# A change to a kernel

A Trainium2 kernel in Tile. Each change is traced through the code before it is run; then its result is given, and at the end why.

## The inputs

From the reference program:

~~~python
D_MODEL = 1024
BATCH = 1
SEQ = 512
DEPTH = 2
HEAD_DIM = 64
N_HEADS_A = D_MODEL // (2 * HEAD_DIM)
N_HEADS_B = D_MODEL // (2 * HEAD_DIM)
N_KV_B = N_HEADS_B // 4
N_HEADS_C = D_MODEL // HEAD_DIM
WINDOW_B = 128
DILATION_PAIRS = ((128, 1), (512, 4), (2048, 16))
BLOCK = 128
D_FF = 4 * D_MODEL
EPS = 1e-6
EVEN_IN_WIDTH = 3 * N_HEADS_A * HEAD_DIM + N_HEADS_B * HEAD_DIM + 2 * N_KV_B * HEAD_DIM
EVEN_MIX_WIDTH = (N_HEADS_A + N_HEADS_B) * HEAD_DIM
ODD_IN_WIDTH = 3 * N_HEADS_C * HEAD_DIM + N_HEADS_C
ODD_MIX_WIDTH = N_HEADS_C * HEAD_DIM
kernel_name = "hybrid_dilated_swa_sink_fox_sqrelu"
_drawn_inputs = setup_inputs
def setup_inputs(seed: int = 0) -> dict:
    key = jax.random.key(seed)
    ks = jax.random.split(key, 18)
    n_even = (DEPTH + 1) // 2
    n_odd = DEPTH // 2
    d = D_MODEL
    def nrm(k, shape, fan_in):
        return jax.random.normal(k, shape, jnp.float32) * fan_in ** -0.5
    def gain(k, shape):
        return 1.0 + 0.02 * jax.random.normal(k, shape, jnp.float32)
    return {
        "x": jax.random.normal(ks[0], (BATCH, SEQ, d), jnp.float32),
        "g_mix": gain(ks[1], (DEPTH, d)),
        "g_mlp": gain(ks[2], (DEPTH, d)),
        "w_in_even": nrm(ks[3], (n_even, d, EVEN_IN_WIDTH), d),
        "a_q_gain": gain(ks[4], (n_even, HEAD_DIM)),
        "a_k_gain": gain(ks[5], (n_even, HEAD_DIM)),
        "b_q_gain": gain(ks[6], (n_even, HEAD_DIM)),
        "b_k_gain": gain(ks[7], (n_even, HEAD_DIM)),
        "b_sinks": 0.5 * jax.random.normal(ks[8], (n_even, N_HEADS_B), jnp.float32),
        "w_out_even": nrm(ks[9], (n_even, EVEN_MIX_WIDTH, d), EVEN_MIX_WIDTH),
        "w_in_odd": nrm(ks[10], (n_odd, d, ODD_IN_WIDTH), d),
        "b_forget": jax.random.uniform(ks[11], (n_odd, N_HEADS_C), jnp.float32, 2.0, 6.0),
        "c_q_gain": gain(ks[12], (n_odd, HEAD_DIM)),
        "c_k_gain": gain(ks[13], (n_odd, HEAD_DIM)),
        "w_out_odd": nrm(ks[14], (n_odd, ODD_MIX_WIDTH, d), ODD_MIX_WIDTH),
        "w_up": nrm(ks[15], (DEPTH, d, D_FF), d),
        "w_down": nrm(ks[16], (DEPTH, D_FF, d), D_FF),
    }
def setup_inputs(seed=0):
    import zlib
    import numpy as np
    out = dict(_drawn_inputs(seed))
    spreads = {}
    factors = {'g_mix': 4.632,
     'a_q_gain': 8.0,
     'a_k_gain': 8.0,
     'b_q_gain': 8.0,
     'b_k_gain': 8.0,
     'c_q_gain': 8.0,
     'c_k_gain': 8.0,
     'b_sinks': 64.0}
    for name, (base, spread) in spreads.items():
        noise = np.random.default_rng([zlib.crc32(name.encode()), seed]).standard_normal(out[name].shape)
        drawn = base * np.exp(spread * noise) if base else spread * noise
        out[name] = __import__('jax').numpy.asarray(drawn.astype(out[name].dtype))
    for name, factor in factors.items():
        out[name] = (out[name] * factor).astype(out[name].dtype)
    return out
~~~

## The kernel

This version passes the check below. Parts that the changes do not touch are left out, as marked.

~~~python
# ... lines 1 to 4 stand in the diff
from concourse import mybir
from concourse.masks import make_identity
F32 = mybir.dt.float32
F32R = mybir.dt.float32r
BF16 = mybir.dt.bfloat16
I32 = mybir.dt.int32
AF = mybir.ActivationFunctionType
OP = mybir.AluOpType
AX = mybir.AxisListType
PSUM = bass.MemoryType.PSUM
P = 128
S = 512
D = 1024
DC = D // P
NT = S // P
FF = 4096
HD = 64
EPS = 1e-6
BIG = 1e30
HA = 8
HC = 16
RAW = 4
NHI = 7
NLO = 7
PAT_OP = (('pool', 'pool'), ('pool', 'dve'), ('pool', 'dve'), ('act', 'pool'))
SQ = (4, 4, 5, 5, 6, 6, 7, 7, 10)
R = 6
PAT_START = (('act', 'dve'), ('act', 'dve'))
WARM = 24
# ... lines 34 to 39 stand in the diff
XL = ((0, 0, 256), (0, 256, 512), (1, 0, 512), (1, 0, 0))
SQP = 5
SENG_W = 'vvvv'
FIN15 = (0, 0, 1, 3, 5)
REST = 11
UNP = True
LD1 = 6
PRE0 = 3
LS = 2
FIN = (0, 0, 1, 1, 2)
FIND = (0, 3, 7, 12, 17)
SCALE = (12, 14, 16, 18)
FIN12 = (0, 5)
RPL = 22
SC3 = (1, 3, 5, 7)
STATS = 3
# ... lines 56 to 62 stand in the diff
YLO = 'dve'
SSQ = "vector"
def trunk(ctx, tc, x, g_mix, g_mlp, w_in_even, a_q_gain, a_k_gain, b_q_gain, b_k_gain, b_sinks,
          w_out_even, w_in_odd, b_forget, c_q_gain, c_k_gain, w_out_odd, w_up, w_down, out):
    nc = tc.nc
    slopes = (2.0 ** (-8.0 * np.arange(1, 17) / 16)).astype(np.float32)
    consts = ctx.enter_context(tc.tile_pool(name="consts", bufs=1))
    small = ctx.enter_context(tc.tile_pool(name="small", bufs=2))
    act = ctx.enter_context(tc.tile_pool(name="act", bufs=14))
    wp = ctx.enter_context(tc.tile_pool(name="wp", bufs=3))
    ps = ctx.enter_context(tc.tile_pool(name="ps", bufs=1, space=PSUM))
    dram = ctx.enter_context(tc.tile_pool(name="dram", bufs=1, space=bass.MemoryType.DRAM))
    def bank(tag, name):
        return ps.tile([P, 512], F32, tag=tag, bufs=BANKS[tag], name=name)
    def slot(name):
        return act.tile([P, 2, 512], F32R, tag="act", name=name)
    def acc_slot(name):
        return act.tile([P, 2, 512], F32, tag="acc", bufs=4, name=name)
    ident = consts.tile([P, P], F32, name="ident")
    make_identity(nc, ident)
    identb = consts.tile([P, P], BF16, name="identb")
    nc.vector.tensor_copy(identb, ident)
    ones = consts.tile([P, P], F32, name="ones")
    nc.vector.memset(ones, 1.0)
    warm = consts.tile([P, 1], F32, name="warm")
    nc.scalar.activation(warm, ones[:, :1], AF.Exp)
    gcol = consts.tile([P, 40], F32, name="gcol")
    gg = consts.tile([P, 3], F32, name="gg")
    nsink = consts.tile([P, HA], F32, name="nsink")
    bfor = consts.tile([P, HC], F32, name="bfor")
    maskb = consts.tile([P, P], BF16, name="maskb")
    nc.gpsimd.memset(maskb, 0.0)
    nc.gpsimd.affine_select(out=maskb, in_=maskb, pattern=[[-1, P]], compare_op=OP.is_ge, fill=-BIG,
                            base=0, channel_multiplier=1)
    xsp = dram.tile([DC // 2, P, 2, 512], F32, name="xsp")
# ... lines 98 to 103 stand in the diff
        y, t1 = (small.tile([P, NT * 8], F32, tag=f"rsq{i}", name="rsq")[:, :NT * n]
                 .rearrange("p (t h) -> p t h", h=n) for i in range(2))
        b = small.tile([P, NT * 8], I32, tag="rsqb", name="rsqb")[:, :NT * n].rearrange("p (t h) -> p t h", h=n)
        nc.vector.tensor_scalar(b, v.bitcast(I32), 1, None, op0=OP.logical_shift_right)
        nc.vector.tensor_scalar(y.bitcast(I32), b, -1.0, float(0x5f3759df), op0=OP.mult, op1=OP.add)
        for k in range(3):
            nc.vector.scalar_tensor_tensor(t1, v, -0.5, y, op0=OP.mult, op1=OP.mult)
            nc.vector.tensor_mul(t1, t1, y)
            nc.vector.scalar_tensor_tensor(dst if k == 2 else y, t1, 1.5, y, op0=OP.add, op1=OP.mult)
    def col_stats(ms):
        v = small.tile([P, NT], F32, tag="msv", name="msv")
        nc.vector.tensor_scalar(v, ms, 1.0 / D, EPS, op0=OP.mult, op1=OP.add)
        nc.vector.tensor_scalar_mul(ecol, v, EPS)
        rsqrt_small(rcol.unsqueeze(2), v.unsqueeze(2))
    def in_order(m):
        if cnt["start"]:
            tc.keep_in_program_order(m)
    def split(dst_h, dst_l, src, eng, lo="dve"):
        if eng == "act":
            in_order(nc.scalar.copy(dst_h, src))
        elif eng == "pool":
            nc.gpsimd.tensor_scalar(dst_h, src, 1.0, 1.0, op0=OP.mult, op1=OP.mult)
        else:
            nc.vector.tensor_copy(dst_h, src)
        in_order((nc.gpsimd if lo == "pool" else nc.vector).tensor_sub(dst_l, src, dst_h.bitcast(F32)))
    def scale_split(dst_h, dst_l, src, g):
        in_order(nc.scalar.activation(dst_h, src, AF.Copy, scale=g))
        in_order(nc.vector.scalar_tensor_tensor(dst_l, src, g, dst_h.bitcast(F32), op0=OP.mult, op1=OP.subtract))
    def mm3(o, wh, wl, xh, xl, start, stop, pin=False, more=False):
        m = nc.tensor.matmul(o, wh, xh, start=start, stop=False, skip_group_check=more)
        if pin:
            tc.keep_in_program_order(m)
        nc.tensor.matmul(o, wl, xh, start=False, stop=False, skip_group_check=more)
        nc.tensor.matmul(o, wh, xl, start=False, stop=stop, skip_group_check=more)
    def parts(src, eng):
# ... lines 139 to 144 left out
        raw = wp.tile([P, kw, w], F32, tag="wraw", bufs=RAW, name="wraw")
# ... lines 146 to 155 left out
    def layer_attention(li, hT, w_in, w_out, stats=None):
        with ExitStack() as c2:
            ap = c2.enter_context(tc.tile_pool(name=f"att{li}", bufs=1, reuse_waits="tile"))
            if li == 0:
                dist = ap.tile([P, 512], mybir.dt.float16, tag="dist", name="dist")
                lt = ap.tile([P, 512], F32, tag="lt", name="lt")
                lb = ap.tile([P, 256], BF16, tag="lb", name="lb")
            vset = [ap.tile([P, NT, 4, P], F32R, tag=f"v{i}", name=f"v{i}") for i in range(2)]
            p3 = ap.tile([P, 2, 512], F32R, tag="PT3", name="PT3")
            nc.gpsimd.memset(p3[:, :, 256:384].bitcast(F32), 0.0)
            def project(cols, use, pat=PAT_ATT, ahead=False):
                n = sum(b - a for a, b in cols)
                outs = [bank("pA", f"pj{t}") for t in range(NT)]
                pairs = 0
                kw = 4 if n == 256 else 2
                w = 1024 // kw if n <= 512 and n in (256, 512) else n
                for k0 in range(0, DC, kw):
                    srcs, o = [], 0
                    for a, b in cols:
                        srcs.append((0, o, w_in[k0 * P:(k0 + kw) * P, a:b]))
                        o += b - a
                    ws = load_w(srcs, w, kw, pat)
                    if ahead:
                        yield 0
                    last = k0 + kw == DC
                    for m in range(NT if last else kw):
                        for k, t in ([(k0 + kk, m) for kk in range(kw)] if last else [(k0 + m, t) for t in range(NT)]):
                            kk = k - k0
                            o = outs[t][:, :n]
                            ts = slice(t * P, (t + 1) * P)
                            xh, xl = hT[k][:, 0, ts], hT[k][:, 1, ts]
                            hi, lo = ws[kk]
                            nc.tensor.matmul(o, xh, hi[:, :n], start=k == 0, stop=False)
                            nc.tensor.matmul(o, xh, lo[:, :n], start=False, stop=False)
                            nc.tensor.matmul(o, xl, hi[:, :n], start=False, stop=k == DC - 1)
                            pairs += 1
                            if pairs % GRAIN == 0:
# ... lines 193 to 216 stand in the diff
                for t in range(NT):
                    nc.tensor.transpose(pt[:, t * P:(t + 1) * P], qk[t // 2][:, t % 2, off:off + P], ident)
                return pt
            def prep_q(qk, off):
                pt = head_T(qk, off)
                both = act.tile([P, 2, 512], F32R, tag="acc", bufs=4, name="qs")
                nc.scalar.copy(both[:, 0], pt)
                nc.vector.tensor_sub(both[:, 1], pt, both[:, 0].bitcast(F32))
                q = ap.tile([P, 2, 512], F32R, tag="Q", bufs=2, name="Q")
                for h in range(2):
                    r = slice(h * HD, (h + 1) * HD)
                    r2 = slice((1 - h) * HD, (2 - h) * HD)
                    nc.sync.dma_start(q[r, h].bitcast(F32), both[r, 0].bitcast(F32))
                    nc.sync.dma_start(q[r2, h].bitcast(F32), both[r, 1].bitcast(F32))
                return q
            def prep_k(qk, off, g):
                pt = head_T(qk, off)
                both = act.tile([P, 2, 512], F32R, tag="acc", bufs=4, name="ks")
                scale_split(both[:, 0], both[:, 1], pt, g)
                ks = []
                for h in range(2):
                    k = ap.tile([P, 2, 512], F32R, tag="K", bufs=3, name="K")
                    r = slice(h * HD, (h + 1) * HD)
                    for r2 in (r, slice((1 - h) * HD, (2 - h) * HD)):
                        nc.sync.dma_start(k[r2].bitcast(F32), both[r].bitcast(F32))
                    ks.append(k)
                return ks
            def prep_v(outs, off, nh, i):
                V = vset[i % 2]
                for t in range(NT):
                    src = outs[t][:, off:off + nh * HD].rearrange("p (h d) -> p h d", d=HD)
                    scale_split(V[:, t, :nh, :HD], V[:, t, :nh, HD:], src, rcol[:, t:t + 1])
                return V
            def scores(q, k, j, kind, h, pr):
                bias = ap.tile([P, 512], F32, tag="bias", bufs=2, name="bias")
                if kind == "a":
                    nc.vector.scalar_tensor_tensor(bias, dist, -8.0 * float(slopes[HA + h]), lt, op0=OP.mult, op1=OP.add)
                elif kind == "b":
                    nc.vector.scalar_tensor_tensor(bias[:, :256], dist[:, 256:], -8.0 * float(slopes[h]), lb,
                                                   op0=OP.mult, op1=OP.add)
                else:
                    nc.sync.dma_start(bias, csp[h:h + 1, :].to_broadcast([P, S]))
                negm = small.tile([P, NT], F32, tag="negm", name="negm")
                den = small.tile([P, NT], F32, tag="den", name="den")
                rden = small.tile([P, NT], F32, tag="rden", name="rden")
                ps_ = []
                for i in range(NT):
                    qs = q[:, j, i * P:(i + 1) * P]
                    s = bank("pB", "S")
                    if kind == "b":
                        k0 = max(i - 1, 0) * P
                        n, nv = 256, (P if i == 0 else 256)
                    else:
                        k0 = 0
                        nv = (i + 1) * P
                        n = max(nv, 256)
                    nc.tensor.matmul(s[:, :n], qs, k[:, 0, k0:k0 + n], start=True, stop=False)
                    nc.tensor.matmul(s[:, :n], qs, k[:, 1, k0:k0 + n], start=False, stop=kind != "c")
# ... lines 275 to 277 left out
                    elif kind == "a":
# ... lines 279 to 281 left out
                    p = ap.tile([P, (i + 1) * P + (4 if i < 2 else 0)], F32, tag=f"P{i}", bufs=2, name="P")
# ... lines 283 to 286 left out
                    nc.vector.tensor_tensor_reduce(
                        out=p[:, :nv], in0=s[:, :nv], in1=b, op0=OP.add, op1=OP.min, scale=-0.125,
# ... lines 289 to 291 left out
                    pr.append(p)
                    ps_.append(p[:, :nv])
                    if i >= 2:
                        i0 = 0 if i == 2 else 3
                        nc.vector.reciprocal(rden[:, i0:i + 1], den[:, i0:i + 1])
                        for n in range(i0, i + 1):
                            if PSC[n] == "a":
                                nc.scalar.activation(ps_[n], ps_[n], AF.Copy, scale=rden[:, n:n + 1])
                            else:
                                nc.gpsimd.tensor_scalar(ps_[n], ps_[n], rden[:, n:n + 1], 1.0, op0=OP.mult, op1=OP.mult)
                    yield
            def values(pr, kind, V, vs, yf, j):
                pts = []
                for c in range(NT):
                    pt = bank("pB", "PT")
                    blocks = [i for i in range(c, NT) if kind != "b" or i <= c + 1]
                    n = len(blocks) * P
                    for i in blocks:
                        kb = c - (max(i - 1, 0) if kind == "b" else 0)
                        nc.tensor.transpose(pt[:, (i - c) * P:(i - c + 1) * P],
                                            pr[i][:, kb * P:(kb + 1) * P], ident)
# ... lines 313 to 316 left out
                    elif c == 2:
# ... lines 318 to 322 left out
                    nc.scalar.copy(dst[:, 0], pt[:, :n])
                    nc.vector.tensor_sub(dst[:, 1], pt[:, :n], dst[:, 0].bitcast(F32))
                    pts.append((rhs, cols))
                    yield
                po = bank("pB", "O")
                for n_, c in enumerate((0, 2, 1, 3) if kind == "b" else (0, 1, 2, 3)):
                    rhs, cols = pts[c]
                    for part in range(2):
                        nc.tensor.matmul(po[:, cols], V[:, c, vs], rhs[:, part], start=n_ == 0 and part == 0,
                                         stop=n_ == 3 and part == 1, skip_group_check=True)
                r = slice(j * HD, (j + 1) * HD)
                nc.scalar.copy(yf[r], po[HD:])
                nc.vector.tensor_add(yf[r], po[:HD], yf[r])
                yield
            ys = [None] * 8
            def head_values(prev):
                if prev is None:
                    return
                pr, kind, V, vs, yf, j, n = prev
                yield from values(pr, kind, V, vs, yf, j)
                if j:
                    y = slot(f"y{li}_{n}")
                    ys[n] = y
                    split(y[:, 0], y[:, 1], yf, "act", YLO)
            last_head = [None]
            pair = []
            def attend(get, koff, V, vslot, kind, h0, np_, y0, then=None):
                for p_ in range(np_):
                    q, kk = pair.pop(0) if pair else get(p_)
                    yf = ap.tile([P, 512], F32, tag="yf", bufs=1, name="yf")
                    yield
                    for j in range(2):
                        h = h0 + 2 * p_ + j
                        pr = []
                        old = head_values(last_head[0])
# ... lines 358 to 366 stand in the diff
                            yield
                        last_head[0] = (pr, kind, V(), vslot(2 * p_ + j), yf, j, y0 + p_)
            def last_values():
                for _ in head_values(last_head[0]):
                    yield
                last_head[0] = None
            def chain(*gens):
                for g in gens:
                    yield from g
            def run(att, dense, points):
                a = d = 0
# ... lines 378 to 389 stand in the diff
                if dense is not None:
                    for _ in dense:
                        pass
            accs = []
            def out_weights(pairs, c0):
                np_ = len(pairs)
                w = 1024 // np_
                runs, k = [], 0
                while k < np_:
                    m = k
                    while m + 1 < np_ and pairs[m + 1] == pairs[m] + 1:
                        m += 1
                    runs.append((k, 0, w_out[pairs[k] * P:(pairs[m] + 1) * P, c0 * P:c0 * P + w]))
                    k = m + 1
                return load_w(runs, w, np_, PAT_OP)
            def out_part(pairs, first, finish=None, tiles=None):
# ... lines 406 to 411 stand in the diff
                        tiles[c0] = out_weights(pairs, c0)
                    ws = tiles[c0]
                    cw = slice(e * P, (e + 1) * P)
                    if first and c % 2 == 0:
                        xl = wp.tile([P, 2, 512], F32, tag="wraw", bufs=RAW, name="xl")
                        nc.sync.dma_start(xl, xsp[c // 2])
                        accs.append(acc_slot(f"acc{li}_{c // 2}"))
                    o = bank("pA", "op")
                    for kk, n in enumerate(pairs):
                        mm3(o, ws[kk][0][:, cw], ws[kk][1][:, cw], ys[n][:, 0], ys[n][:, 1], kk == 0, kk == np_ - 1)
                    a = accs[c // 2][:, c % 2]
# ... lines 423 to 429 stand in the diff
                def use(outs):
                    st["v", g] = prep_v(outs, 0, 4, i)
                return use
            def qk_use(key, nh, *sq):
                def use(outs):
                    st["qk", key] = norm_heads(outs, nh, *sq)
                return use
            def all_of(gen):
                for _ in gen:
                    pass
            if li == 0:
                def qk_a(g):
                    return project([(g * 256, g * 256 + 256), (512 + g * 256, 512 + g * 256 + 256)], qk_use(g, 8),
                                   *((PAT_START, True) if g == 0 else ()))
                def v_a(g):
                    return project([(1024 + g * 256, 1024 + g * 256 + 256)], v_use(g, 0), PAT_START if g == 0 else PAT_ATT)
                def get_a(g, p_):
                    qk = st["qk", g]
                    return prep_q(qk, p_ * P), prep_k(qk, 256 + p_ * P, gg[:, 0:1])
                def att_a(g, then=None):
                    return attend(lambda p_: get_a(g, p_), 256, lambda: st["v", g], lambda j: j, "a", 4 * g, 2, 2 * g, then)
                def kv_b():
                    def use(outs):
                        st["v", 3] = prep_v(outs, P, 2, 1)
                        st["k", "b"] = norm_heads(outs, 2)
                    return project([(2048, 2304)], use, PAT_START)
                def get_b(p_):
                    if p_ == 0:
                        st["kb"] = prep_k(st["k", "b"], 0, gg[:, 1:2])
                    k = st["kb"][p_ // 2]
                    return prep_q(st["qk", "b"], p_ * P), [k, k]
                def att_b(then):
                    return attend(get_b, 0, lambda: st["v", 3], lambda j: j // 4, "b", 0, 4, 4, then)
                tables, first, qk0 = make_tables(ap, dist, lt, lb), start(ap, hT), qk_a(0)
                next(tables)
                for i, n in enumerate((1, 1 + 8 // GRAIN, 1 + 8 // GRAIN, 1 + 8 // GRAIN)):
                    cnt["start"] = i < STARTPIN
                    next(first)
                    for _ in range(n):
                        next(qk0)
                    if i == 0:
                        next(tables)
                cnt["start"] = False
                for _ in range(8 // GRAIN):
                    next(qk0)
                next(first)
                all_of(qk0)
                all_of(v_a(0))
# ... lines 478 to 484 stand in the diff
                    return project([(g * 256, g * 256 + 256), (1024 + g * 256, 1024 + g * 256 + 256)], qk_use(g, 8))
                def v_c(g):
                    return project([(2048 + g * 256, 2048 + g * 256 + 256)], v_use(g, g))
                def vf_c():
                    def use(outs):
                        forget(ap, outs)
                        v_use(0, 0)(outs)
                    return project([(2048, 2304), (3072, 3088)], use, PAT_START)
                def get_c(g, p_):
                    qk = st["qk", g]
                    return prep_q(qk, p_ * P), prep_k(qk, 256 + p_ * P, gg[:, 2:3])
                def att_c(g):
                    return attend(lambda p_: get_c(g, p_), 256, lambda: st["v", g], lambda j: j, "c", 4 * g, 2, 2 * g,
                                  (("qk", g + 1), lambda p_: get_c(g + 1, p_)) if g < 3 else None)
                g = vf_c()
                for _ in range(STATS):
                    next(g)
                stats()
                all_of(g)
                all_of(qk_c(0))
# ... lines 505 to 511 stand in the diff
            return accs, finish
    def squares(c, a, ssum, pool, on_pool=0):
        if c == 0:
            nc.scalar.activation(ssum, a, AF.Square)
        else:
            sq = pool.tile([P, 512], F32, tag="b", bufs=2, name="sqx")
            nc.scalar.activation(sq, a, AF.Square)
            (nc.gpsimd if c < on_pool else nc.vector).tensor_add(ssum, ssum, sq)
    def token_sums(ssum, pin=False):
        pc = bank("pB", "pc")
        for t in range(NT):
            m = nc.tensor.matmul(pc[:, t:t + 1], ssum[:, t * P:(t + 1) * P], ones[:, :1], start=True, stop=True)
            if pin:
                tc.keep_in_program_order(m)
        return pc[:, :NT]
    def start(ap, hT):
        xt = [acc_slot(f"x{i}") for i in range(4)]
        def load_x(half, a, b):
            for i in range(2):
                nc.sync.dma_start(xt[2 * half + i][:, :, a:b],
                                  x[0, i * 256:(i + 1) * 256, half * 512 + a:half * 512 + b]
                                  .rearrange("(t p) d -> p t d", p=P))
        def gains(rows, n, o):
            pg = bank("pA", "pg")
            nc.tensor.transpose(pg[:, :n], rows[:n, :], ident[:n, :n])
            in_order(nc.vector.tensor_copy(gcol[:, o:o + n], pg[:, :n]))
        def chunk(c):
            pt = bank("pB", "xT")
            for t in range(NT):
                m = nc.tensor.transpose(pt[:, t * P:(t + 1) * P],
                                        xt[c // 4 * 2 + t // 2][:, t % 2, (c % 4) * P:(c % 4 + 1) * P], ident)
                if PEPIN:
                    in_order(m)
            h = slot(f"h0_{c}")
            scale_split(h[:, 0], h[:, 1], pt, gcol[:, c:c + 1])
            hT.append(h)
            def spill():
                if c % 2 == 0:
                    xs.append(ap.tile([P, 2, 512], F32, tag="qk", bufs=4, name="xs"))
                nc.scalar.copy(xs[-1][:, c % 2], pt)
# ... lines 552 to 555 left out
        for _ in range(WARM):
            nc.tensor.matmul(w[:, :P], identb, identb, start=True, stop=True)
        xs, todo = [], []
        ms = small.tile([P, 2, NT], F32, tag="ms0", name="ms0")
        rows = ap.tile([P, P], F32, tag="P0", bufs=2, name="rows")
        nc.sync.dma_start(rows[:16], g_mix.rearrange("l (c p) -> (l c) p", p=P))
        for pair, (half, a, b) in enumerate(XL):
            if b:
                load_x(half, a, b)
            if pair == 0:
                gains(rows, 16, 0)
            for c in (2 * pair, 2 * pair + 1):
                todo.append(chunk(c))
            yield
# ... lines 570 to 572 left out
            if pair % 2:
                half = pair // 2
                for t in range(NT):
                    junk = ap.tile([P, 512], F32, tag="sq", bufs=1, name="junk")
                    m = nc.scalar.activation(junk, xt[2 * half + t // 2][:, t % 2], AF.Square,
# ... lines 578 to 582 left out
        for i, g in enumerate((a_q_gain, a_k_gain, b_q_gain, b_k_gain, c_q_gain, c_k_gain)):
            nc.sync.dma_start(rows[16 + i:17 + i, :].rearrange("o (r d) -> o r d", r=2),
                                bass.AP(tensor=g.tensor, offset=g.offset, ap=[[HD, 1], [0, 2], [1, HD]]))
        sink = small.tile([P, HA], F32, tag="sink", name="sink")
        nc.sync.dma_start(sink, bass.AP(tensor=b_sinks.tensor, offset=b_sinks.offset, ap=[[0, P], [1, HA]]))
        nc.gpsimd.tensor_scalar(nsink, sink, -1.0, 1.0, op0=OP.mult, op1=OP.mult)
# ... lines 589 to 592 left out
        nc.vector.tensor_mul(gg, gcol[:, 32:38:2], gcol[:, 33:38:2])
        yield
    def make_tables(ap, dist, lt, lb):
# ... lines 596 to 603 left out
        in_order(nc.vector.tensor_scalar(lt, dist, 128.0, None, op0=OP.is_le))
        for m in (3, 15):
            in_order(nc.vector.tensor_scalar(mi, di, m, None, op0=OP.bitwise_and))
            in_order(nc.vector.tensor_scalar(f, mi, 0.0, None, op0=OP.is_equal))
            in_order(nc.vector.tensor_add(lt, lt, f))
        in_order(nc.vector.tensor_scalar(f, dist, 0.0, None, op0=OP.is_ge))
        in_order(nc.vector.tensor_mul(lt, lt, f))
        yield
        in_order(nc.vector.tensor_scalar(f, lt, 0.0, -8.0 * BIG, op0=OP.is_equal, op1=OP.mult))
        for n in (2, 3):
            in_order(nc.vector.tensor_scalar(mf, lt, float(n), float(8 * np.log(n)), op0=OP.is_equal, op1=OP.mult))
            in_order(nc.vector.tensor_add(f, f, mf))
        in_order(nc.vector.tensor_copy(lt, f))
        in_order(nc.vector.tensor_scalar(f[:, :256], dist[:, 256:], 0.0, -8.0 * BIG, op0=OP.is_lt, op1=OP.mult))
        in_order(nc.vector.tensor_scalar(lb, dist[:, 256:], 128.0, -8.0 * BIG, op0=OP.is_ge, op1=OP.mult))
        in_order(nc.vector.tensor_add(lb, lb, f[:, :256]))
        yield
    def forget(ap, outs):
        z = ap.tile([P, NT, HC], F32, tag="fz", name="fz")
        for t in range(NT):
            nc.vector.scalar_tensor_tensor(z[:, t], outs[t][:, 256:256 + HC], rcol[:, t:t + 1], bfor,
                                           op0=OP.mult, op1=OP.add)
        pz = bank("pB", "pz")
        for t in range(NT):
# ... lines 628 to 633 left out
        nc.vector.scalar_tensor_tensor(lf, pz[:HC], 0.0, e, op0=OP.min, op1=OP.subtract)
        nc.vector.tensor_scalar_mul(lf, lf, -8.0)
        one = ap.tile([HC, S], F32, tag="sq", bufs=2, name="one")
        nc.vector.memset(one, 1.0)
        cc = ap.tile([HC, S], F32, tag="yf", bufs=1, name="cc")
        nc.vector.tensor_tensor_scan(cc, one, lf, 0.0, op0=OP.mult, op1=OP.add)
        nc.scalar.dma_start(csp, cc)
    def mlp(li, accs, attention_end, last):
        with ExitStack() as c2:
            mp = c2.enter_context(tc.tile_pool(name=f"mlp{li}", bufs=1, reuse_waits="tile"))
# ... lines 644 to 656 left out
            def halves(dst_h, dst_l, src):
                sca(nc.scalar.copy(dst_h, src))
                late.append(lambda: vec(nc.vector.tensor_sub(dst_l, src, dst_h.bitcast(F32))))
# ... lines 660 to 664 left out
            def finish(c, a):
                scale_split(xin[:, 0, c], xin[:, 1, c], a, gcol[:, 16 + 8 * li + c:17 + 8 * li + c])
# ... lines 667 to 677 left out
            def mean_squares():
                if last:
                    vec(nc.vector.tensor_scalar(r2col, token_sums(ssum, True), 1.0 / D, EPS, op0=OP.mult, op1=OP.add))
# ... lines 681 to 684 left out
                vec(nc.vector.tensor_scalar(ssum, pr, 1.0 / D, EPS, op0=OP.mult, op1=OP.add))
# ... lines 686 to 690 left out
            def scale_residual(dp, eng="gg"):
                for e in range(2):
                    scale(accs[dp][:, e], eng[e])
            r2col = small.tile([P, NT], F32, tag="r2col", name="r2col")
            items = [("U", u) for u in range(4)]
            for g in range(4):
                if g < 3:
                    items.append(("U", 4 * g + 4))
                if last:
                    items.append(("T", g))
# ... lines 701 to 705 left out
            for j, it in enumerate(items):
                first.append(len(pos))
                pos += [(j, p) for p in range({"D": 7, "T": 28}.get(it[0], 4))]
            NP = len(pos)
            raws, sums, ready, res, store = {}, {}, {}, {}, {}
            wd = w_down[li].rearrange("(u e p) c -> e p u c", e=2, p=P)
            def load(j):
# ... lines 713 to 715 left out
                raws[j] = [wp.tile([P, 4, 256], F32, tag="wraw", bufs=RAW, name="wraw") for _ in range(2)]
                for h in range(2):
                    if it[0] != "U":
                        src = wd[h, :, 4 * it[1]:4 * it[1] + 4, it[2] * 256:it[2] * 256 + 256]
                    else:
                        src = w_up[li, h * 512:(h + 1) * 512, it[1] * 256:it[1] * 256 + 256].rearrange(
# ... lines 722 to 724 left out
            def load_t(n):
                for j, it in enumerate(items):
                    q = LOADS.get(n - first[j]) if it[0] == "T" else None
                    if q is None:
                        continue
# ... lines 730 to 732 left out
                            r = wp.tile([P, 2, 512], F32, tag="wraw", bufs=RAW, name="wraw")
# ... lines 734 to 738 left out
            def sums_t(n):
# ... lines 740 to 744 left out
                a11, a12, a21, s = (raws.get((j, q, kp)) for q in (11, 12, 21, 22))
                if i == 1:
                    vec(nc.vector.tensor_add(s, a21, s))
                elif i == 2:
                    vec(nc.vector.tensor_sub(s, s, a11))
                elif i == 3:
                    vec(nc.vector.tensor_sub(a21, a11, a21))
                elif i == 4:
# ... lines 753 to 755 left out
            def ws(j, i):
# ... lines 757 to 761 left out
                op, x, y = {1: (OP.add, quarter(j, 21), quarter(j, 22)), 2: (OP.subtract, sums.get((j, 1)), quarter(j, 11)),
                            3: (OP.subtract, quarter(j, 11), quarter(j, 21)),
                            4: (OP.subtract, quarter(j, 12), sums.get((j, 2)))}[i]
# ... lines 765 to 769 left out
            ORDER = ((11, "b11", "X"), (1, "t1", "Z"), (2, "t2", "Y"), (4, "b22", "Z"), (3, "t3", "Y"), (12, "b21", "X"),
# ... lines 771 to 778 left out
            def prep(n):
# ... lines 780 to 782 left out
                if items[j][0] == "T":
                    i = {1: 22, 2: 22, 3: 21, 4: 22, 22: 220}.get(ORDER[p // 4][0], ORDER[p // 4][0])
# ... lines 785 to 798 left out
            def up(j, p, hi, lo):
                if p % 2 == 0:
                    res[j, p] = bank(("pA", "pB")[items[j][1] % 2 if last else j % 2], "up")
# ... lines 802 to 818 left out
            def direct_end(j, p):
# ... lines 820 to 827 left out
                h = slot("hn")
                g = gcol[:, 8 * (li + 1) + c:8 * (li + 1) + c + 1]
                sca(nc.scalar.activation(h[:, 0], a, AF.Copy, scale=g))
                vec(nc.vector.scalar_tensor_tensor(h[:, 1], a, g, h[:, 0].bitcast(F32), op0=OP.mult, op1=OP.subtract))
                squares(c, a, res["ssum2"], sq_pool)
                hn.append(h)
                if c % 2:
                    nc.scalar.dma_start(xsp[dp], accs[dp])
            def product(j, p, hi, lo):
                it = items[j]
                _, name, bk = ORDER[p]
# ... lines 839 to 849 left out
            def product_t(j, p, hi, lo):
                i, k = divmod(p, 4)
                _, name, bk = ORDER[i]
                new = (j, bk) not in res
                if new:
                    res[j, bk] = [bank("pB" if bk == "Z" else "pA", bk) for _ in range(2)]
# ... lines 856 to 858 left out
                if p == 2:
                    res[j, "Y"] = [bank("pA", "Y") for _ in range(2)]
# ... lines 861 to 871 left out
                if j == len(items) - 1 and i == 6:
                    res["end", k] = hi, lo
                    block(0, k, hi, lo)
                    if k == 3:
                        for kk in range(4):
                            block(1, kk, *res["end", kk])
# ... lines 878 to 880 left out
            def combine_t(j, p):
                if p % 4 != 3:
                    return
                i, _, bk = ORDER[p // 4]
                for b in range(2):
                    o = res[j, bk][b]
                    if i == 11:
                        sca(nc.scalar.copy(res[j, "Y"][b], o))
                        continue
# ... lines 890 to 892 left out
                    vec(nc.vector.scalar_tensor_tensor(a, o, r2col[:, m:m + 1], a, op0=OP.mult, op1=OP.add))
# ... lines 894 to 896 left out
            def rest_T(n):
                e, t, b = n // 4, n // 2 % 2, n % 2
                if b == 0:
                    pool_, tag, bufs = {(0, 0): (act, "act", 14), (0, 1): (mp, "rest", 1)}.get((e, t), (act, "acc", 4))
# ... lines 901 to 906 left out
                sca(nc.scalar.copy(rest[e, t][:, b], pt))
# ... lines 908 to 913 left out
            def combine(j, p):
                i, _, bk = ORDER[p]
                o = res[j, bk]
                a = accs[items[j][2]]
                if i == 11:
                    sca(nc.scalar.copy(res[j, "Y"], o))
# ... lines 920 to 923 left out
            def unit_end(j):
                u = items[j][1]
                v = res[j]
                def square():
                    for e in range(2):
                        sca(nc.scalar.activation(v[:, e], v[:, e], AF.Square))
                def whole(e):
                    s = slot("s") if u < 15 else mp.tile([P, 2, 512], F32R, tag="t24", bufs=2, name="s")
                    halves(s[:, 0], s[:, 1], v[:, e])
                    store[u, e] = s
                def part(e):
                    sca(nc.scalar.activation(v[:, e], v[:, e], AF.Square))
# ... lines 936 to 939 left out
                if not last and u >= 12:
# ... lines 941 to 944 left out
                def b_part():
                    s = mp.tile([P, 2, 256], F32R, tag="b11", bufs=5, name="b11")
                    halves(s[:, 0], s[:, 1], v[:, 0, :256])
                    s2 = slot("b2")
# ... lines 949 to 951 left out
                def t_part(i):
                    if i and u % 4 == 0 and u:
                        s = mp.tile([P, 2, 512], F32R, tag="t24", bufs=2, name="t24")
                    else:
                        s = slot("t13" if i == 0 else "t24")
# ... lines 957 to 963 left out
            def at(n, f):
                todo.setdefault(n, []).append(f)
            def plan(j):
# ... lines 967 to 970 left out
                if not last and u >= 12:
# ... lines 972 to 976 left out
            class sq_pool:
                @staticmethod
                def tile(shape, dt, tag=None, bufs=None, name=None):
                    return mp.tile([P, 512], F32, tag="sq", bufs=2, name=name)
# ... lines 981 to 983 left out
            if last:
# ... lines 985 to 991 left out
            def end(n):
# ... lines 993 to 996 left out
                if not last and items[j] == ("U", 15):
                    if p % 2:
                        unit_end(j)[p // 2]()
                elif n + 1 == NP or pos[n + 1][0] != j:
# ... lines 1001 to 1004 left out
            for _ in range(PRE0):
# ... lines 1006 to 1015 left out
            for n, (j, p) in enumerate(pos):
# ... lines 1017 to 1020 left out
                end(n - 1)
# ... lines 1022 to 1025 left out
            end(NP - 1)
# ... lines 1027 to 1031 left out
            if last:
                return None
            return hn, lambda: col_stats(token_sums(res["ssum2"]))
    accs, end = layer_attention(0, [], w_in_even[0], w_out_even[0])
    hT, stats = mlp(0, accs, end, False)
    accs, end = layer_attention(1, hT, w_in_odd[0], w_out_odd[0], stats)
    mlp(1, accs, end, True)
_INS = ["x", "g_mix", "g_mlp", "w_in_even", "a_q_gain", "a_k_gain", "b_q_gain", "b_k_gain", "b_sinks",
        "w_out_even", "w_in_odd", "b_forget", "c_q_gain", "c_k_gain", "w_out_odd", "w_up", "w_down"]
def kernel(**inputs):
    import concourse.bacc as bacc
    from concourse.bass_utils import run_bass_kernel_spmd
    nc = bacc.Bacc("TRN2", target_bir_lowering=False, num_devices=1)
    arrays, args = {}, []
    for name in _INS:
        a = np.ascontiguousarray(inputs[name])
        arrays[f"in_{name}"] = a
        args.append(nc.dram_tensor(f"in_{name}", a.shape, mybir.dt.from_np(a.dtype), kind="ExternalInput").ap())
    o = nc.dram_tensor("out_0", (1, S, D), F32, kind="ExternalOutput").ap()
    with tile.TileContext(nc) as tc:
        with ExitStack() as ctx:
# ... lines 1053 to 1055 left out
~~~

## The check

Each version is built for the chip and then run in the instruction-level simulator with its race detector on. The run must end, and the outputs must be finite and agree with the reference within bounds. A version can fail by a data race, a semaphore race, a deadlock, NaN or inf, wrong values, a read of memory that it has not written, or a refusal by the build. The simulator fills memory that was never written with NaN and refuses most reads of bytes that still belong to an earlier tile. Tile gives a tile its slot at its first write; tiles of one tag take their slots in the order in which the code first writes them, while other ready work may be reordered; a deadlock over slots is found when the kernel is built. The race detector takes semaphore waits and drains, with what follows from them, as order. Queue order serves between TensorE's matmuls and transposes, except in the row-tile case below; on another engine it does not order a compute instruction's write after an earlier compute instruction's read, whatever the distance. It also counts as data races, when nothing orders them, two engines on one PSUM bank and 32-partition quadrant, reads included; two matmuls from different row tiles of one tiling mode into one bank and quadrant; and two Pool instructions in which different Q7 cores both read or both write the same 16 partitions, the cores being counted from each operand's start partition. A wait on an engine's compute instruction covers its earlier compute instructions. Most reads of SBUF or PSUM bytes last written under another tensor's name are refused, padding included.

## Change 1, to the kernel above

~~~diff
--- before.py
+++ after.py
@@ -1,4 +1,4 @@
-from contextlib import ExitStack
+from contextlib import ExitStack, contextmanager
 import numpy as np
 import concourse.bass as bass
 import concourse.tile as tile
@@ -34,6 +34,8 @@
 PSC = 'ggga'
 GRAIN = 4
 PRE = 0
+LATER = 100
+LATER_PAIR = 40
 STARTPIN = 4
 JPIN = 1
 PEPIN = True
@@ -56,7 +58,7 @@
 PINS = 'pgva'
 TENG = 'vvvv'
 BANKS = {'pA': 4, 'pB': 4}
-SKEW = 200
+SKEW = 300
 LAGS = (1, 1, 1)
 PAT_MLP = (("act", "dve"),)
 PAT_ATT = (('pool', 'dve'), ('pool', 'pool'))
@@ -98,6 +100,11 @@
     csp = dram.tile([HC, S], F32, name="csp")
     rcol = consts.tile([P, NT], F32, name="rcol")
     ecol = consts.tile([P, NT], F32, name="ecol")
+    @contextmanager
+    def later(n):
+        tc.cur_priority += n
+        yield
+        tc.cur_priority -= n
     cnt = {"hi": 0, "start": STARTPIN}
     def rsqrt_small(dst, v):
         n = v.shape[2]
@@ -193,24 +200,30 @@
                                 yield GRAIN / 32 * n
                 use(outs)
                 yield 0
-            def norm_heads(outs, nh, sq_tag="sq", sq_bufs=1 + li):
+            def norm_heads(outs, nh):
                 w = nh * HD
-                qk = [ap.tile([P, 2, 512], F32, tag="qk", bufs=4, name="qk") for _ in range(2)]
+                if nh > 2:
+                    qk = [ap.tile([P, 2, 512], F32, tag="qk", bufs=4, name="qk") for _ in range(2)]
+                else:
+                    qk = act.tile([P, 2, 512], F32, tag="acc", bufs=4, name="kb")
+                    qk = [qk[:, i].rearrange("p (t c) -> p t c", t=2) for i in range(2)]
                 ss = small.tile([P, NT, 8], F32, tag="ss", name="ss")
                 for t in range(NT):
-                    q = qk[t // 2][:, t % 2, :w]
-                    nc.scalar.copy(q, outs[t][:, :w])
-                    sq = ap.tile([P, 512], F32, tag=sq_tag, bufs=sq_bufs, name="sq")
-                    nc.scalar.activation(sq[:, :w], outs[t][:, :w], AF.Square)
-                    nc.vector.reduce_sum(ss[:, t, :nh], sq[:, :w].rearrange("p (h d) -> p h d", d=HD), axis=AX.X)
-                v = small.tile([P, NT, 8], F32, tag="ssv", name="ssv")
-                nc.vector.scalar_tensor_tensor(v[:, :, :nh], ss[:, :, :nh], 1.0 / HD,
-                                               ecol.unsqueeze(2).to_broadcast([P, NT, nh]), op0=OP.mult, op1=OP.add)
-                rs = small.tile([P, NT, 8], F32, tag="rs", name="rs")
-                rsqrt_small(rs[:, :, :nh], v[:, :, :nh])
-                for t in range(NT):
-                    q = qk[t // 2][:, t % 2, :w].rearrange("p (h d) -> p h d", d=HD)
-                    nc.vector.tensor_mul(q, q, rs[:, t, :nh].unsqueeze(2).to_broadcast([P, nh, HD]))
+                    nc.scalar.copy(qk[t // 2][:, t % 2, :w], outs[t][:, :w])
+                with later(LATER):
+                    for t in range(NT):
+                        q = qk[t // 2][:, t % 2, :w]
+                        sq = ap.tile([P, 512], F32, tag="sq", bufs=1 + li, name="sq")
+                        nc.scalar.activation(sq[:, :w], q, AF.Square)
+                        nc.vector.reduce_sum(ss[:, t, :nh], sq[:, :w].rearrange("p (h d) -> p h d", d=HD), axis=AX.X)
+                    v = small.tile([P, NT, 8], F32, tag="ssv", name="ssv")
+                    nc.vector.scalar_tensor_tensor(v[:, :, :nh], ss[:, :, :nh], 1.0 / HD,
+                                                   ecol.unsqueeze(2).to_broadcast([P, NT, nh]), op0=OP.mult, op1=OP.add)
+                    rs = small.tile([P, NT, 8], F32, tag="rs", name="rs")
+                    rsqrt_small(rs[:, :, :nh], v[:, :, :nh])
+                    for t in range(NT):
+                        q = qk[t // 2][:, t % 2, :w].rearrange("p (h d) -> p h d", d=HD)
+                        nc.vector.tensor_mul(q, q, rs[:, t, :nh].unsqueeze(2).to_broadcast([P, nh, HD]))
                 return qk
             def head_T(qk, off):
                 pt = bank("pB", "qkT")
@@ -358,9 +371,11 @@
                         for i, _ in enumerate(scores(q, kk[j], j, kind, h, pr)):
                             yield
                             if j and i == PRE and p_ + 1 < np_:
-                                pair.append(get(p_ + 1))
+                                with later(LATER_PAIR):
+                                    pair.append(get(p_ + 1))
                             elif j and i == PRE and then is not None and then[0] in st:
-                                pair.append(then[1](0))
+                                with later(LATER_PAIR):
+                                    pair.append(then[1](0))
                             if i >= LAGS["abc".index(kind)] and next(old, 0) is None:
                                 yield
                         for _ in old:
@@ -378,12 +393,13 @@
                 while att is not None:
                     (a0, d0), (a1, d1) = next((p, q) for p, q in zip(points, points[1:]) if a < q[0] or q is points[-1])
                     if dense is not None and d < d0 + (d1 - d0) * (a - a0) / (a1 - a0):
-                        c = next(dense, None)
-                        if c is None:
+                        c = next(dense, "end")
+                        if c == "end":
                             dense = None
-                        else:
+                        elif c is not None:
                             d += c
-                    elif next(att, "end") == "end":
+                            continue
+                    if next(att, "end") == "end":
                         att = None
                     else:
                         a += 1
@@ -406,6 +422,8 @@
                 np_ = len(pairs)
                 w = 1024 // np_
                 tiles = tiles or {}
+                while any(ys[n] is None for n in pairs):
+                    yield None
                 for c in range(DC):
                     c0, e = c // (w // P) * (w // P), c % (w // P)
                     if c0 not in tiles:
@@ -423,7 +441,7 @@
                     nc.vector.tensor_add(a, o, xl[:, c % 2] if first else a)
                     if finish is not None:
                         finish(c, a)
-                    yield 32 * np_
+                    yield 16 * np_
             tiles = {}
             st = {}
             def v_use(g, i):
@@ -478,7 +496,7 @@
                 run(chain(att_a(0, (("qk", "b"), get_b)), att_b((("qk", 1), lambda p_: get_a(1, p_))), att_a(1), last_values()),
                     chain(kv_b(), project([(1536, 2048)], qk_use("b", 8)), qk_a(1), v_a(1),
                           out_part([0, 1, 4, 5], True), out_part([6, 7], False)),
-                    [(0, SKEW / 2), (33, 768 + SKEW), (109, 1536 + SKEW), (152, 2930)])
+                    [(0, SKEW), (33, 768 + SKEW), (109, 1536 + SKEW), (152, 2304)])
                 last = [2, 3]
             else:
                 def qk_c(g):
@@ -505,7 +523,7 @@
                 run(chain(*[att_c(g) for g in range(4)], last_values()),
                     chain(*[f(g) for g in range(1, 4) for f in (qk_c, v_c)],
                           out_part([0, 1, 2, 3], True), out_part([4, 5], False)),
-                    [(0, SKEW / 2), (33, 768 + SKEW), (71, 1536 + SKEW), (109, 2304 + SKEW), (152, 3700)])
+                    [(0, SKEW), (33, 768 + SKEW), (71, 1536 + SKEW), (109, 2304 + SKEW), (152, 3072)])
                 last = [6, 7]
             def finish(f):
                 all_of(out_part(last, False, f, tiles))
~~~

### Trace

1. The diff, hunk by hunk.
 - Import: adds `contextmanager`.
 - Constants: `LATER = 100`, `LATER_PAIR = 40`, and `SKEW` from 200 to 300.
 - `later(n)`: raises `tc.cur_priority` around a block, then lowers it.
 - `norm_heads`: for `nh == 2` the result moves from tag "qk" to a tile `kb` of pool `act`, tag "acc", bufs 4. The squares read the SBUF copy, and the statistics sit under `later`.
 - `attend`: the early `get` calls sit under `later`.
 - `run`: a dense `None` now falls through to one attention step.
 - `out_part`: yields `None` while a needed `ys` is missing. Its cost per chunk falls from `32 * np_` to `16 * np_`.
 - Points: layer 0 ends at (152, 2304), layer 1 at (152, 3072), and both start at `SKEW`.

2. `later`. Could the priority remain raised? `norm_heads` and the `get` functions hold no `yield`, so each `with` closes in one call. It changes only priority; Tile still derives data dependencies from accesses.

3. Operands of `norm_heads`. `kb` is [128, 2, 512] F32, and each half viewed as "p (t c)" with t=2 is [128, 2, 256]. With w=128, `qk[t // 2][:, t % 2, :w]` stays inside it. `head_T(qk, 0)` reads columns 0:128, which the four copies wrote. The Square on ScalarE now reads SBUF, which is legal. `ss[:, t, :nh]` is written for t=0..3 before `v` reads it. No unwritten read follows from these lines.

4. `kb` as a holder of an "acc" slot. With target 300 at a=0, `kv_b` (256) finishes at once and `kb` is written after the start-up x tiles. Its reader is `prep_k(st["k", "b"], ...)` in `get_b(0)`, called in the second pair of `att_a(0)`. Until then three slots serve the transient `qs` and `ks`, whose readers are DMAs into Q and K. That closes: one of four slots is held and the others turn over.

5. Attention steps. A head yields 4 times in `scores` and drains 5 yields of the previous head's `values`. A pair yields once more: 1+9+9=19. The first head has no previous one, so `att_a(0)` takes 33. `att_b` takes 76 to reach 109, `att_a(1)` takes 38 to reach 147, and the last values bring 152. These match the constants 33, 109 and 152.

6. Dense amounts in layer 0. A 256-column project gives 8 yields of 32, or 256; a 512-column one gives 8 yields of 64, or 512. `kv_b` and the B queries make 768; `qk_a(1)` and `v_a(1)` bring 1536. Then `out_part([0, 1, 4, 5], True)` yields `16 * 4` = 64 per chunk, 512 in all, and `out_part([6, 7], False)` adds 256, for 2304. That agrees with the new last point.

7. When does the first `out_part` begin? Between (33, 1068) and (109, 1836) the target passes 1536 at a=79.3. `ys[5]` is set when the second B pair's last values end, in the call made at a=81. The new guard yields `None` until then, `run` goes on to attention, and entry is at a=82. A read of a `None` entry is closed by that guard.

8. Which chunks run when? `accs.append(acc_slot(...))` happens at even c, and `a = accs[c // 2][:, c % 2]` is first written by `nc.vector.tensor_add(a, o, ...)` in that chunk. Chunk c runs once the target exceeds 1536+64c.
 - c=0: a=82.
 - c=2, above 1664: at a=92 the target is 1068+59*768/76=1664.2, so it runs there.
 - c=4, above 1792: a=105.
 - c=6, above 1920: at a=117 the target is 1836+468*8/43=1923.1, so it runs there.
 All four accumulators are therefore written in code order by a=117.

9. Is any "acc" tile still to be requested? `qs` and `ks` are `act.tile(..., tag="acc", bufs=4)`, the same pool and tag as `acc_slot`. The early `get(p_ + 1)` runs after the first score yield of head j=1. In `att_a(1)` the pair yield is number 110, head 0 takes 111 to 119, and head 1's first score is 120. The call therefore comes when the loop moves on from a=120, after c=6 at a=117. `get_a(1, 1)` then asks for a `qs` and a `ks`, with accumulators 0 to 3 ahead in all four slots.

10. Can an accumulator be released first? `accs` is returned by `layer_attention`, updated by `out_part([6, 7], False)` and by `out_part(last, False, f, tiles)` with `last = [2, 3]`, then read by the MLP. `ys[3]` is the output of `att_a(1)`'s second pair, whose Q and K come from that same `qs` and `ks`. So `qs` waits for an accumulator slot, the accumulator's later accesses wait for `ys[3]`, and `ys[3]` waits for `qs`. The cycle closes.

11. Could the old schedule have had the same cycle? There `SKEW` was 200 and a chunk cost 128. At a=120 the target was 1736+1194*11/43=2041.4, below the 2048 that c=4 needs. Two accumulators were held and two slots were left for `qs` and `ks`. The halved chunk cost, with the new points, moves c=4 and c=6 ahead of the last request.

12. Could `later` let `qs` go first? It makes that `get` later in priority, and tiles of one tag are first written in code order anyway. Code order places accumulators 2 and 3 earlier, so priority does not break the cycle.

13. Layer 1. Dense work before `out_part` is 2304 and the target passes that at a=94.2; `ys[3]` is ready by a=82. c=6 needs above 2688; at a=117 the target is 2604+468*8/43=2691.1. The last `get_c` call again comes at a=120. The same cycle stands there.

14. PSUM and other orders. The changed code uses the "pA" and "pB" tags through the same `bank` calls. Tile tracks the new reads and writes, and no manual semaphore is added, so no race appears in the printed lines.

15. Weighing. Operands, priorities and `kb`'s lifetime close. The "acc" cycle follows from fixed code order, not timing, so it is certain on every schedule, and the build meets it before any run. The forecast is a deadlock over the four "acc" slots, first at layer 0's last query and key preparation.

Verdict before the run: it deadlocks (chance of passing: 5 in 100).

### Result

The version deadlocked.

~~~text
DeadlockException: Deadlock detected!
Tile qs_2496 (needed by I-2497, InstTensorCopy from kernel.py::236) is waiting for a slot of tag 'acc' of pool 'act' (bufs=4); all of that tag's slots are held by acc0_0_2023, acc0_1_2150, acc0_2_2323, acc0_3_2447.
Tile wraw_2997 (needed by I-2999, InstDMACopy from kernel.py::741) is waiting for a slot of tag 'wraw' (without tag= or offset=, a tile's tag is its name) of pool 'wp' (bufs=4); all of that tag's slots are held by wraw_2865, wraw_2970, wraw_2971, wraw_2996.
If the tiles on a line above must be live at the same time, raise bufs= for their tag or give some of them another tag.
  line 1069, in kernel: with tile.TileContext(nc) as tc:
~~~

## Trying a fix

Steps 8 to 10 found it: `qs_2496` is the request at a=120, and `acc0_0_2023`, `acc0_1_2150`, `acc0_2_2323` and `acc0_3_2447` are the four accumulators. The `wraw_2997` line likely follows from that stall. Chunk 6 must come after that request, in layer 1 too (step 13).

~~~diff
--- before.py
+++ after.py
@@ -497,5 +497,5 @@
                     chain(kv_b(), project([(1536, 2048)], qk_use("b", 8)), qk_a(1), v_a(1),
                           out_part([0, 1, 4, 5], True), out_part([6, 7], False)),
-                    [(0, SKEW), (33, 768 + SKEW), (109, 1536 + SKEW), (152, 2304)])
+                    [(0, SKEW), (33, 768 + SKEW), (109, 1536 + SKEW), (124, 1920), (152, 2304)])
                 last = [2, 3]
             else:
@@ -524,5 +524,5 @@
                     chain(*[f(g) for g in range(1, 4) for f in (qk_c, v_c)],
                           out_part([0, 1, 2, 3], True), out_part([4, 5], False)),
-                    [(0, SKEW), (33, 768 + SKEW), (71, 1536 + SKEW), (109, 2304 + SKEW), (152, 3072)])
+                    [(0, SKEW), (33, 768 + SKEW), (71, 1536 + SKEW), (109, 2304 + SKEW), (124, 2688), (152, 3072)])
                 last = [6, 7]
             def finish(f):
~~~

Chunk 6 needs a target above 1920 in layer 0 and 2688 in layer 1, so it now runs after a=124, past the request at a=120. Three accumulators are then held; `qs` and `ks` take the fourth slot in turn, since the DMAs that free `qs` precede `ks`. No space is added. The risk is an unseen fault, in the left-out MLP lines or the independent `wraw` report, or a numerical one in the changed statistics. Chance of passing: 85 in 100.

The patched version passed the check.

The run confirms that holding chunk 6 back past step 120 in both layers lets the build finish; the patched version was not run on a chip. The `wraw` line, whose reading rested partly on left-out lines, went too. "Chunk 6 must come after that request" is too strong: another tag for `qs` and `ks` would also serve. The patch cures the fault by moving chunk 6's start from a=117 to a=125. No run tested the layer 1 hunk alone.

## Why change 1 failed

The check's description gives the rule: tiles of one tag get their slots in code order. A long-lived tile may not take the last slot before a transient on which its own release depends.

In the passing kernel a chunk cost 128, and the target at step 120 was 2041.4, below the 2048 at which chunk 4 starts. Two slots stayed free, by one step: at 121 the target is 2069.2.

On a chip. The build stops while the instructions are being ordered, so no program exists and nothing reaches a chip.

The trace in hindsight. The trace's verdict was right, and steps 8 to 10 decided it. The recount gives the same 1664.2, 1923.1, 2041.4 and 2691.1. The message bears out step 12: the raised priority did not let `qs` precede the accumulators. Step 13's layer 1 cycle was never seen in a message, since the failing build named layer 0's tiles; its arithmetic holds, and the patched version covers it with (124, 2688). The trace did not foresee the `wraw` line, which went once the "acc" cycle was broken.

To carry over. When a change alters the pacing of interleaved generators, recount at which step each long-lived tile of a shared tag is first written, and check that a slot remains for every later transient of that tag on which the long-lived tiles' last use depends.
